# A change to a kernel

A Trainium2 kernel in raw Bass. Each change is traced through the code before it is run; then its result is given, and at the end why.

## The inputs

From the reference program:

~~~python
D_MODEL = 1024
BATCH = 1
SEQ = 512
DEPTH = 2
N_MIXERS = 2
N_LAYERS_A = (DEPTH + N_MIXERS - 1) // N_MIXERS
N_LAYERS_B = DEPTH // N_MIXERS
LRU_WIDTH = D_MODEL
LRU_HEADS = 4
LRU_HEAD_DIM = LRU_WIDTH // LRU_HEADS
CONV_WIDTH = 4
LRU_C = 8.0
MIN_RAD = 0.9
MAX_RAD = 0.999
POOL_WINDOWS = (2, 4, 8, 16)
POOL_GROUPS = len(POOL_WINDOWS)
POOL_GROUP_DIM = D_MODEL // POOL_GROUPS
D_FF = 4 * D_MODEL
N_MOD = 6
EPS = 1e-6
GRID_W = 64
HEAD_DIM = 64
NA_HEADS = 6
NA_WIN_H = 8
NA_WIN_W = 16
A_WIDTH = NA_HEADS * HEAD_DIM
MLA_HEADS = 6
MLA_Q_RANK = 256
MLA_KV_RANK = 128
MLA_NOPE = 64
MLA_ROPE = 32
MLA_QK = MLA_NOPE + MLA_ROPE
MLA_V = 64
B_WIDTH = MLA_HEADS * MLA_V
ROPE_THETA = 10000.0
Q_BLOCK = 128
CONV_GROUPS = 4
CONV_CH = CONV_GROUPS * HEAD_DIM
CONV_W = 3
C_WIDTH = CONV_CH
D_MIX = A_WIDTH + B_WIDTH + C_WIDTH
IN_SIZES = (A_WIDTH, A_WIDTH, A_WIDTH, MLA_Q_RANK, MLA_KV_RANK, MLA_ROPE, C_WIDTH, C_WIDTH, C_WIDTH)
IN_COLS = sum(IN_SIZES)
N_EXPERTS = 16
def setup_inputs(seed=0):
    out = dict(first_inputs(seed))
    for name, value in second_inputs(seed + 1).items():
        if name != "x":
            out[name + "_2"] = value
    return out
def setup_inputs(seed=0):
    import zlib
    import numpy as np
    out = dict(_drawn_inputs(seed))
    spreads = {}
    factors = {'lru_b_y': 3.88,
     'lru_b_in': 2.736,
     'lru_conv_b': 2.758,
     'lru_b_a': 8.0,
     'lru_b_x': 8.0,
     'lru_b_out': 3.597,
     'q_norm_a_2': 4.64,
     'k_norm_a_2': 5.401,
     'cq_norm_2': 4.184,
     'q_norm_b_2': 4.882,
     'k_norm_b_2': 4.885,
     'b_router_2': 5.633}
    for name, (base, spread) in spreads.items():
        noise = np.random.default_rng([zlib.crc32(name.encode()), seed]).standard_normal(out[name].shape)
        drawn = base * np.exp(spread * noise) if base else spread * noise
        out[name] = jnp.asarray(drawn.astype(out[name].dtype))
    for name, factor in factors.items():
        out[name] = (out[name] * factor).astype(out[name].dtype)
    return out
~~~

## The kernel

This version passes the check below. Parts that the changes do not touch are left out, as marked.

~~~python
from contextlib import ExitStack
import concourse.bass as bass
from concourse import mybir
F32 = mybir.dt.float32
U32 = mybir.dt.uint32
ACT = mybir.ActivationFunctionType
ALU = mybir.AluOpType
AX = mybir.AxisListType
P = 128
D = 1024
S = 512
KC = D // P
TC = S // P
FF = 4096
FC = FF // P
DEPTH = 2
EPS = 1e-6
WINDOWS = (2, 4, 8, 16)
PAD = 16
GRID = 64
NA_HEADS, HD = 6, 64
A_W = NA_HEADS * HD
RPB_H, RPB_W = 15, 31
TOEP = 2 * GRID - 1
B_HEADS, QK, NOPE, ROPE, VD = 6, 96, 64, 32, 64
QR, KVR = 256, 128
CONV = 256
EXPERTS, CAP, EFF = 16, 64, 1024
SLOT = 4096
GELU_C = 0.7978845608028654
VROWS = 35
DVE_LAYER = 173
ROW_A = dict(norm_mix_g=0, norm_ffn_g=16, lru_b_y=32, lru_b_in=40, lru_conv_w=48, lru_conv_b=80,
             lru_b_a=88, lru_b_x=96, lru_lambda=104, lru_b_out=112, pool_scale=120)
B_MOD, B_FINAL, B_C, B_ROWS = 0, 96, 104, 112
G_MIX, G_FFN, G_OUT, G_CQ, G_CKV, G_CONV, G_QA, G_KA = 0, 8, 16, 24, 26, 27, 33, 34
C_ID, C_FLIP, C_MASK, C_COS, C_SIN, C_INV, C_N = 0, 128, 256, 320, 384, 448, 512
class Chain:
    def __init__(self, eng, sem):
        self.eng, self.sem, self.n, self.loops = eng, sem, 0, []
    def value(self):
        v = self.n
        for reg, per in self.loops:
            v = reg * per + v
        return v
    def __call__(self, ins):
        self.n += 1
        ins.then_inc(self.sem, 1)
        self.eng.wait_ge(self.sem, self.value())
    def enter(self, reg, per):
        self.loops.append((reg, per))
        return self.n
    def leave(self, n0, count):
        reg, per = self.loops.pop()
        assert self.n - n0 == per, (self.n - n0, per)
        self.n = n0 + per * count
class Settle:
    def __init__(self, eng, sem):
        self.eng, self.sem = eng, sem
    def __call__(self):
        self.eng.sem_inc(self.sem, 1)
    def wait_ge(self, sem, value):
        self.eng.wait_ge(sem, value)
        if not isinstance(value, int):
            self()
def R1_IN(s, f):
    if s:
        return 16 * (f + 1)
    return 16 * (f + 1) + (112 if f >= 2 else 0) + (48 if f >= 7 else 0)
def one(ap):
    return ap.rearrange("p a n -> p (a n)")
def program(nc, a, out):
    with ExitStack() as ctx:
        def sb(name, shape, dt=F32):
            return ctx.enter_context(nc.sbuf_tensor(name, shape, dt))
        def sem(name):
            return ctx.enter_context(nc.semaphore(name))
        arena = sb("arena", [P, 50176])
        def at(lo, n, pat=None, **kw):
            v = arena[:, lo:lo + n]
            return v.rearrange(pat, **kw) if pat else v
        ps = ctx.enter_context(nc.psum_tensor("ps", [P, 8, 512], F32))
# ... lines 83 to 85 left out
        vrow = sb("vrow", [P, 3, P])
        vA = sb("vA", [P, P])
        vB = sb("vB", [P, B_ROWS])
        v2 = sb("v2", [P, DEPTH * VROWS])
        modc = sb("modc", [P, 96])
        small = sb("small", [P, 16, 8])
        qkg = sb("qkg", [P, 2, DEPTH, QK])
        wr = sb("wr", [P, DEPTH, KC, EXPERTS])
# ... lines 94 to 115 left out
        R = 32768
# ... lines 117 to 123 left out
        W = R + 11776
# ... lines 125 to 163 left out
        toep = nc.dram_tensor("toep", (DEPTH, NA_HEADS * RPB_H * TOEP), F32, kind="Internal").ap()
        xn_dram = nc.dram_tensor("xn_rows", (S, D), F32, kind="Internal").ap()
# ... lines 166 to 168 left out
        names = """const_in vecB_in vecA_in vec2_in x_in toep_zero rpb_in toep_out
          vec_T vec_cols xr_T x_done cond_t cond mod_sum mod_ps mod_cols
          sq_done ss_done inv_done rstd_done hn_part h_done
          lam lru_const
# ... lines 173 to 183 left out
        sm = {n: sem(n) for n in names}
# ... lines 185 to 192 left out
        F_FFN = ([3, 3, 3, 2], [8, 7, 7, 6])
        O_FFN = (0, 1)
        R1_FILLS = (12, 11, 11, 10)
        USES = [9, 9, 17, 17, 18, 18]
# ... lines 197 to 205 left out
            def fill(s, dst, src):
                if fills[s] >= 1:
                    sp.wait_ge(r1_used[s], fills[s])
                fills[s] += 1
                sp.dma_start(dst, src).then_inc(r1_in[s], 16)
            def k_rows(w, c0, c1, k0=0, k1=KC):
                return w.rearrange("(k p) n -> p k n", p=P)[:, k0:k1, c0:c1]
            def slot(s, k):
                return ring1[s].rearrange("p (k n) -> p k n", k=k)
# ... lines 215 to 233 left out
            def ffn(l):
                f0, o = F_FFN[l], O_FFN[l]
                settle()
                with sp.Fori(0, 2) as i:
                    for b in range(4):
                        s = (o + b) % 4
                        sp.wait_ge(r1_used[s], i + f0[s])
                        sp.dma_start(slot(s, KC), a["ffn_w1"][l].rearrange("(k p) n -> p k n", p=P)
                                     [:, :, bass.ds(i * 2048 + 512 * b, 512)]).then_inc(r1_in[s], 16)
                settle()
                with sp.Fori(0, 2) as i:
                    for b in range(4):
                        s = (o + b) % 4
                        sp.wait_ge(r1_used[s], i + (f0[s] + 2))
                        sp.dma_start(slot(s, FC), a["ffn_w2"][l].rearrange("(k p) n -> p k n", p=P)
                                     [:, :, bass.ds(i * 512 + P * b, P)]).then_inc(r1_in[s], 16)
# ... lines 250 to 275 left out
                def bias_tiles(h, i):
                    src = toep[bass.ds(l, 1), bass.ds(h * (RPB_H * TOEP), RPB_H * TOEP)]
                    for q in range(2):
                        view = bass.AP(src.tensor, src.offset + (1 - q) * TOEP, [[1, GRID], [1, 13 * TOEP + GRID]])
                        sp.dma_start(bias[i][q * GRID:(q + 1) * GRID].rearrange("p r n -> p (r n)")
                                     [:, 0:13 * TOEP + GRID], view).then_inc(bias_in[i], 16)
# ... lines 282 to 312 left out
                def half(e):
                    return e // 2 if isinstance(e, int) else pair_i
# ... lines 315 to 323 left out
        def _(act):
            settle = Settle(act, sm["settled"])
            def A(out, in_, *args, **kw):
                if settling:
                    settle()
                return nc.scalar.activation(out, in_, *args, **kw)
# ... lines 330 to 344 left out
            def second_vectors(l):
                o = l * VROWS
                for n, r, k in (("norm_mix_2", G_MIX, 8), ("norm_ffn_2", G_FFN, 8), ("out_norm_2", G_OUT, 8),
                                ("cq_norm_2", G_CQ, 2), ("ckv_norm_2", G_CKV, 1)):
                    act.dma_start(vrow[o + r:o + r + k, 2, :],
                                  a[n][l].rearrange("(r p) -> r p", p=P)).then_inc(sm["vec2_in"], 16)
                act.dma_start(vrow[o + G_CONV:o + G_CONV + 6, 2, :],
                              a["conv_w_2"][l].rearrange("w (r p) -> (w r) p", p=P)).then_inc(sm["vec2_in"], 16)
                for n, r in (("q_norm_a_2", G_QA), ("k_norm_a_2", G_KA)):
                    for i in range(2):
                        act.dma_start(vrow[o + r:o + r + 1, 2, HD * i:HD * i + HD],
                                      a[n][l:l + 1, :]).then_inc(sm["vec2_in"], 16)
            act.wait_ge(sm["vec_cols"], 1)
            A(small[:, 0, :], vB[:, B_C:B_C + 8], ACT.Tanh, scale=0.5).then_inc(sm["cond_t"], 1)
            for k in range(KC):
                act.wait_ge(sm["xr_T"], k + 1)
                A(xT[:, k, :], ps[:, k % 4, :], ACT.Copy).then_inc(sm["x_done"], 1)
            act.wait_ge(sm["vec_T"], 2)
            A(vA[:, :], ps[:, 4, 0:P], ACT.Copy).then_inc(sm["vec_cols"], 1)
            act.wait_ge(sm["vec_cols"], 2)
            A(small[:, 1, :], vA[:, 104:112], ACT.Abs).then_inc(sm["lam"], 1)
            act.wait_ge(sm["lam"], 1)
            A(small[:, 2, :], small[:, 1, :], ACT.Exp, scale=-1.0).then_inc(sm["lam"], 1)
            A(small[:, 3, :], vA[:, 88:96], ACT.Copy, scale=0.5).then_inc(sm["lru_const"], 1)
            A(small[:, 4, :], vA[:, 96:104], ACT.Copy, scale=0.5).then_inc(sm["lru_const"], 1)
            def second_tables():
                for l in range(DEPTH):
# ... lines 372 to 383 left out
            def norm(u):
                for k in range(KC):
                    act.wait_ge(sm["x_done"], 8 * u + k + 1)
                    A(squares[u][:, k, :], xT[:, k, :], ACT.Square).then_inc(sm["sq_done"], 1)
                act.wait_ge(sm["inv_done"], u + 1)
                A(tmp[1], tmp[0], ACT.Sqrt).then_inc(sm["rstd_done"], 1)
                if u == 4:
                    return
                l, g, sh = u // 2, 5 + u, (0, 3)[u % 2]
                for k in range(KC):
                    act.wait_ge(sm["hn_part"], 8 * u + k + 1)
                    dst = hp[:, k, PAD:] if u == 2 else hT[:, k, :]
                    A(dst, hT[:, k, :], ACT.Identity, scale=small[:, g, k:k + 1],
                      bias=modc[:, l * 48 + sh * 8 + k:l * 48 + sh * 8 + k + 1]).then_inc(sm["h_done"], 1)
            norm(0)
            second_tables()
            settling.append(1)
            with act.Fori(0, 2) as i:
                for b in range(4):
                    c, t = i * 4 + b, tmp[2 + b % 2]
                    act.wait_ge(sm["y_ps"], c + 1)
                    A(one(gelu_b[:, bass.ds(c, 1), :]), ps[:, b, :], ACT.Identity,
                      bias=vA[:, bass.ds(c + 32, 1)]).then_inc(sm["y_sb"], 1)
                    act.wait_ge(sm["y_sb"], c + 1)
                    A(t, one(gelu_b[:, bass.ds(c, 1), :]), ACT.Square).then_inc(sm["y_sq"], 1)
# ... lines 409 to 412 left out
            def x_in(c, b):
                act.wait_ge(sm["xi_ps"], c + 1)
                A(one(xr[:, bass.ds(c, 1), 3:515]), ps[:, b, :], ACT.Identity,
                  bias=vA[:, bass.ds(c + 40, 1)]).then_inc(sm["xi_sb"], 1)
            def gates(c, j):
                t, n0 = tmp[2 + j], c * 3
                act.wait_ge(sm["gate_ps"], c + 1)
                A(t, ps[:, 2 + 2 * j, :], ACT.Tanh, scale=0.5, bias=small[:, 3, bass.ds(c, 1)]).then_inc(sm["gate_act"], 1)
                act.wait_ge(sm["gate_act"], n0 + 1)
                A(one(xr[:, bass.ds(c, 1), 0:512]), t, ACT.Tanh, scale=small[:, 10, bass.ds(c, 1)],
                  bias=small[:, 10, bass.ds(c, 1)]).then_inc(sm["gate_act"], 1)
                act.wait_ge(sm["gate_free"], c + 1)
                A(tmp[4 + j], ps[:, 3 + 2 * j, :], ACT.Tanh, scale=0.5, bias=small[:, 4, bass.ds(c, 1)]).then_inc(sm["gate_act"], 1)
            act.wait_ge(sm["lru_const"], 3)
            for j in range(2):
# ... lines 428 to 442 left out
            def ffn(l):
                with act.Fori(0, 2) as i:
                    for b, j in ((b, j) for b in range(4) for j in range(4)):
                        c = i * 16 + (4 * b + j)
                        act.wait_ge(sm["f1_ps"], c + (l * 32 + 1))
                        if j == 3:
                            act.sem_inc(r1_used[(O_FFN[l] + b) % 4], 1)
                        act.wait_ge(sm["u_free"], c + (l * 32 + 3))
                        A(tmp[2 + j % 2], ps[:, j, :], ACT.Relu).then_inc(sm["relu_done"], 1)
# ... lines 452 to 463 left out
                def norm2(w):
                    for t in range(TC):
                        if w == 1:
                            act.wait_ge(sm["x_added"], l * 8 + (2 * t + 2))
                        A(xn[:, t, :], x_tok[:, t, :], ACT.Square, accum_out=st[:, t:t + 1]).then_inc(sm["n_ss"], 1)
                    act.wait_ge(sm["n_inv"], l * 2 + (w + 1))
                    A(st[:, 8:12], st[:, 4:8], ACT.Sqrt).then_inc(sm["n_rstd"], 1)
                    for k in range(KC):
                        act.wait_ge(sm["xt_ps"], l * 16 + (8 * w + k + 1))
                        A(hnT[:, k, :], ps[:, 4 + k % 2, :], ACT.Copy,
                          scale=gain[:, (G_MIX, G_FFN)[w] + k:(G_MIX, G_FFN)[w] + k + 1]).then_inc(sm["hn_ready"], 1)
# ... lines 475 to 480 left out
                def head_root(i):
                    act.wait_ge(sm["qk_ss"], l * 2 + (i + 1))
                    A(st[:, 48:96], st[:, 48:96], ACT.Sqrt).then_inc(sm["qk_r"], 1)
# ... lines 484 to 510 left out
                def stage(kind, p, dp, steps):
                    for i in steps:
                        act.wait_ge(sm["st_T"], l * 18 + p * (2, 4)[kind] + ((0, 6)[kind] + (2, 4)[kind] * dp + i + 1))
                        if kind == 0:
                            for rows, h in ((slice(0, P), 0),) if i == 0 else ((slice(0, HD), 0), (slice(HD, P), 1)):
                                ins = A((qT, kT)[i][rows, h, :], ps[rows, 4 + i, :], ACT.Copy,
                                        scale=gain[rows, G_QA + i:G_QA + i + 1])
                            ins.then_inc(sm["st_copied"], 1)
                        else:
                            A((qT, kT)[i // 2][0:QK, i % 2, :], ps[0:QK, 4 + i % 2, :], ACT.Copy).then_inc(sm["st_copied"], 1)
                    if steps[-1] == (1, 3)[kind]:
                        act.sem_inc(sm["stage_free"], 1)
# ... lines 523 to 568 left out
        def _(dve):
            V = nc.vector
# ... lines 571 to 578 left out
            dve.wait_ge(sm["cond_t"], 1)
            cond = small[:, 13, :]
            chain(V.scalar_tensor_tensor(small[:, 14, :], small[:, 0, :], 1.0, vB[:, B_C:B_C + 8], add, mul))
            V.tensor_scalar(cond, small[:, 14, :], 0.5, None, mul).then_inc(sm["cond"], 1)
            dve.wait_ge(sm["cond"], 1)
            for j in range(2):
                for half in range(2):
                    dve.wait_ge(r1_in[2 * j + half], 16)
                    w = ring1[2 * j + half].rearrange("p (k n) -> p k n", k=4)
                    for kk in range(4):
                        k = 4 * half + kk
                        if k == 0:
                            ins = V.tensor_scalar(acc0[j], w[:, kk, :], cond[:, 0:1], None, mul)
                        else:
                            ins = V.scalar_tensor_tensor(acc0[j], w[:, kk, :], cond[:, k:k + 1], acc0[j], mul, add)
                        if kk == 3:
                            ins.then_inc(r1_used[2 * j + half], 1)
                            dve.wait_ge(r1_used[2 * j + half], 1)
                        else:
                            chain(ins)
            def mod_columns(n):
                l, j = divmod(n, 6)
                dve.wait_ge(sm["mod_ps"], n + 1)
                V.tensor_tensor(modc[:, 8 * n:8 * n + 8], ps[:, 7, 8 * n:8 * n + 8], vB[:, 8 * n:8 * n + 8], add) \
                    .then_inc(sm["mod_cols"], 1)
                if j in (1, 4):
                    dve.wait_ge(sm["mod_cols"], n + 1)
                    u = 2 * l + (j == 4)
                    g = (0, 16)[j == 4] + 8 * l
                    V.scalar_tensor_tensor(small[:, 5 + u, :], modc[:, 8 * n:8 * n + 8], 1.0, vA[:, g:g + 8], add, mul) \
                        .then_inc(sm["gain_done"], 1)
            def mean_square(u):
                dve.wait_ge(sm["ss_done"], u + 1)
                chain(V.tensor_scalar(tmp[0], ps[:, 6, :], 1.0 / D, EPS, mul, add))
                V.reciprocal(tmp[0], tmp[0]).then_inc(sm["inv_done"], 1)
            def norm(u):
                if u not in (0, 2):
                    mean_square(u)
                dve.wait_ge(sm["rstd_done"], u + 1)
                for k in range(KC):
                    if u < 4:
                        V.tensor_tensor(hT[:, k, :], xT[:, k, :], tmp[1], mul).then_inc(sm["hn_part"], 1)
                    else:
                        V.scalar_tensor_tensor(hT[:, k, :], xT[:, k, :], vB[:, B_FINAL + k:B_FINAL + k + 1],
                                               tmp[1], mul, mul).then_inc(sm["fin_done"], 1)
            mean_square(0)
            dve.wait_ge(sm["vec_cols"], 2)
            dve.wait_ge(sm["lam"], 2)
            e, z, z2, q = small[:, 2, :], small[:, 11, :], small[:, 12, :], small[:, 14, :]
            chain(V.tensor_scalar(z, e, 2.0, None, add))
            chain(V.reciprocal(z, z))
            chain(V.tensor_tensor(z, z, e, mul))
            chain(V.tensor_tensor(z2, z, z, mul))
            chain(V.tensor_scalar(q, z2, 1.0 / 15, None, mul))
            for n in (13, 11, 9, 7, 5, 3):
                chain(V.scalar_tensor_tensor(q, q, 1.0 / n, z2, add, mul))
            chain(V.scalar_tensor_tensor(q, q, 1.0, z, add, mul))
            chain(V.tensor_scalar(z2, vA[:, 104:112], -1.0, 0.0, mul, ALU.max))
            chain(V.scalar_tensor_tensor(z, q, 2.0, z2, mul, add))
            V.tensor_scalar(small[:, 10, :], z, -2.0, None, mul).then_inc(sm["lru_const"], 1)
            mod_columns(0)
            mod_columns(1)
            dve.wait_ge(sm["gain_done"], 1)
            V.memset(xr[:, :, 0:3], 0.0)
            norm(0)
            with dve.Fori(0, 2) as i:
                n0 = chain.enter(i, 4)
                for b in range(4):
                    c, t = i * 4 + b, tmp[2 + b % 2]
                    g = one(gelu_b[:, bass.ds(c, 1), :])
                    dve.wait_ge(sm["y_sq"], c + 1)
                    chain(V.tensor_scalar(t, t, 0.044715, 1.0, mul, add))
                    V.tensor_tensor(t, t, g, mul).then_inc(sm["y_arg"], 1)
                    dve.wait_ge(sm["y_tanh"], c + 1)
                    V.scalar_tensor_tensor(g, t, 1.0, g, add, mul)
                chain.leave(n0, 2)
            mod_columns(2)
            dve.wait_ge(sm["vec_T"], 3)
            V.tensor_copy(v2[:, :], ps[:, 4, 0:DEPTH * VROWS]).then_inc(sm["vec_cols"], 1)
            def conv(c):
                dve.wait_ge(sm["xi_sb"], c + 1)
                o = one(xc[:, bass.ds(c, 1), :])
                chain(V.tensor_scalar(o, one(xr[:, bass.ds(c, 1), 0:512]), vA[:, bass.ds(c + 48, 1)],
                                      vA[:, bass.ds(c + 80, 1)], mul, add))
                for w in range(1, 4):
                    ins = V.scalar_tensor_tensor(o, one(xr[:, bass.ds(c, 1), w:w + 512]), vA[:, bass.ds(c + (48 + 8 * w), 1)],
                                                 o, mul, add)
                    if w < 3:
                        chain(ins)
                    else:
                        ins.then_inc(sm["conv_done"], 1)
            def recur(h, j):
                c = h * 2 + j
                T = one(xr[:, bass.ds(c, 1), 0:512])
                v = one(gate_v[:, bass.ds(c, 1), :])
                dve.wait_ge(sm["gate_ps"], h * 2 + 2)
                dve.wait_ge(sm["gate_act"], c * 3 + 3)
                V.scalar_tensor_tensor(v, tmp[4 + j], 1.0, one(xc[:, bass.ds(c, 1), :]), add, mul) \
                    .then_inc(sm["gate_free"], 1)
                dve.wait_ge(sm["gate_free"], c + 3)
                chain(V.tensor_scalar(tmp[0], T, -1.0, 1.0, mul, add))
                chain(V.reciprocal(tmp[0], tmp[0]))
                V.tensor_tensor(v, v, tmp[0], mul)
                chain(V.scalar_tensor_tensor(one(xc[:, bass.ds(c, 1), :]), T, 1.0, tmp[0], add, mul))
                V.tensor_scalar(T, T, -1.0, 1e-30, mul, ALU.max).then_inc(sm["neg_done"], 1)
            conv(0)
            conv(1)
            with dve.Fori(0, 2) as h:
                n0 = chain.enter(h, 12)
                conv(h * 2 + 2)
                conv(h * 2 + 3)
                dve.wait_ge(sm["conv_done"], h * 2 + 4)
                recur(h, 0)
                recur(h, 1)
                chain.leave(n0, 2)
            mod_columns(3)
            conv(6)
            conv(7)
            dve.wait_ge(sm["conv_done"], 8)
            for h in (2, 3):
                recur(h, 0)
                recur(h, 1)
            mod_columns(4)
            with dve.Fori(0, KC) as c:
                n0 = chain.enter(c, 2)
                h, v = one(xr[:, bass.ds(c, 1), 0:512]), one(gate_v[:, bass.ds(c, 1), :])
                dve.wait_ge(sm["sqrt_done"], c + 1)
                chain(V.tensor_tensor(v, v, h, mul))
                chain(V.tensor_tensor_scan(h, one(xc[:, bass.ds(c, 1), :]), v, 0.0, mul, add))
                V.scalar_tensor_tensor(one(hT[:, bass.ds(c, 1), :]), h, 0.5, one(gelu_b[:, bass.ds(c, 1), :]), mul, mul).then_inc(sm["z_done"], 1)
                chain.leave(n0, KC)
            for c in range(KC):
                dve.wait_ge(sm["wo_ps"], c + 1)
                t = tmp[2 + c % 2]
                chain(V.tensor_scalar(t, ps[:, c % 4, :], vA[:, 112 + c:113 + c], modc[:, 16 + c:17 + c], add, mul))
                V.tensor_tensor(xT[:, c, :], xT[:, c, :], t, add).then_inc(sm["x_done"], 1)
            for s in (1, 2):
                dve.sem_inc(r1_used[s], 1)
            def ffn(l):
                with dve.Fori(0, 8) as i:
                    for j in range(4):
                        c = i * 4 + j
                        dve.wait_ge(sm["relu_done"], c + (32 * l + 1))
                        V.tensor_tensor(one(u2[:, bass.ds(c, 1), :]), tmp[2 + j % 2], ps[:, j, :], mul).then_inc(sm["u_free"], 1)
                if l == 0:
                    mod_columns(6)
                    mod_columns(7)
                    mod_columns(8)
                else:
                    mod_columns(11)
                    dve.wait_ge(sm["mod_cols"], 12)
                with dve.Fori(0, 2) as i:
                    for b in range(4):
                        c = i * 4 + b
                        x = one(xT[:, bass.ds(c, 1), :])
                        dve.wait_ge(sm["f2_ps"], c + (8 * l + 1))
                        dve.sem_inc(r1_used[(O_FFN[l] + b) % 4], 1)
                        V.scalar_tensor_tensor(x, ps[:, b, :], modc[:, bass.ds(c + (48 * l + 40), 1)], x, mul, add) \
                            .then_inc(sm["x_done"], 1)
            mod_columns(5)
            norm(1)
            ffn(0)
            mean_square(2)
            chain(V.tensor_tensor(small[:, 9, :], modc[:, 64:72], vA[:, 120:128], mul))
            V.memset(hp[:, :, 0:PAD], 0.0)
            for i in range(2):
                V.memset(pw[i][:, :, 0:PAD], 0.0)
            norm(2)
            mod_columns(9)
            mod_columns(10)
            for g, win in enumerate(WINDOWS):
                dve.wait_ge(sm["h_done"], 16 + 2 * g + 2)
                if g >= 1:
                    dve.wait_ge(sm["pool_done"], g)
                src = x0 = hp[:, 2 * g:2 * g + 2, :]
                w, n = 1, 0
                while w < win:
                    dst = pw[n % 2]
                    chain(V.tensor_tensor(dst[:, :, PAD:], src[:, :, PAD:], src[:, :, PAD - w:PAD + S - w], add))
                    src, w, n = dst, 2 * w, n + 1
                inv = const[:, C_INV + 16 * g:C_INV + 16 * g + 16].unsqueeze(1).to_broadcast([P, 2, 16])
                V.scalar_tensor_tensor(hT[:, 2 * g:2 * g + 2, 16:], src[:, :, PAD + 16:], 1.0 / win,
                                       x0[:, :, PAD + 16:], mul, sub)
                chain(V.tensor_tensor(src[:, :, PAD:PAD + 16], src[:, :, PAD:PAD + 16], inv, mul))
                V.tensor_tensor(hT[:, 2 * g:2 * g + 2, 0:16], src[:, :, PAD:PAD + 16], x0[:, :, PAD:PAD + 16], sub) \
                    .then_inc(sm["pool_done"], 1)
            for c in range(KC):
                dve.wait_ge(sm["wp_ps"], c + 1)
                V.scalar_tensor_tensor(xT[:, c, :], ps[:, c % 4, :], small[:, 9, c:c + 1], xT[:, c, :], mul, add) \
                    .then_inc(sm["x_done"], 1)
            dve.sem_inc(r1_used[0], 1)
            norm(3)
            ffn(1)
            norm(4)
            for t in range(TC):
                for half in range(2):
                    n = 2 * t + half
                    dve.wait_ge(sm["fin_T"], n + 1)
                    ins = V.tensor_copy(x_tok[:, t, 512 * half:512 * half + 512], ps[:, n % 4, :])
                    ins.then_inc(sm["fin_copied"], 1)
            dve.wait_ge(sm["fin_copied"], 8)
            chain(V.memset(st[:, 156:157], 0.0))
            V.tensor_copy(st[:, 157:158], st[:, 156:157]).then_inc(sm["x_ready"], 16)
            with dve.Fori(0, DEPTH) as l:
                c0 = chain.enter(l, DVE_LAYER)
                gain = st[:, 96:96 + VROWS]
                def norm2(w):
                    dve.wait_ge(sm["n_ss"], l * 8 + (4 * w + 4))
                    chain(V.tensor_scalar(st[:, 4:8], st[:, 0:4], 1.0 / D, EPS, mul, add))
                    V.reciprocal(st[:, 4:8], st[:, 4:8]).then_inc(sm["n_inv"], 1)
                    dve.wait_ge(sm["n_rstd"], l * 2 + (w + 1))
                    for t in range(TC):
                        V.tensor_scalar(xn[:, t, :], x_tok[:, t, :], st[:, 8 + t:9 + t], None, mul).then_inc(sm["xn_done"], 1)
                norm2(0)
                dve.wait_ge(sm["proj_copied"], l * 16 + 16)
                chain(V.tensor_tensor(p3sq, p3[:, :, 0:384], p3[:, :, 0:384], mul))
                V.tensor_reduce(st[:, 16:20], p3sq[:, :, 0:QR], AX.X, add)
                chain(V.tensor_reduce(st[:, 20:24], p3sq[:, :, QR:], AX.X, add))
                V.tensor_scalar(st[:, 16:20], st[:, 16:20], 1.0 / QR, EPS, mul, add)
                chain(V.tensor_scalar(st[:, 20:24], st[:, 20:24], 1.0 / KVR, EPS, mul, add))
                V.reciprocal(st[:, 16:24], st[:, 16:24]).then_inc(sm["c_ss"], 1)
                dve.wait_ge(sm["c_r"], l + 1)
                for t in range(TC):
                    V.tensor_scalar(p3[:, t, 0:QR], p3[:, t, 0:QR], st[:, 24 + t:25 + t], None, mul)
                    V.tensor_scalar(p3[:, t, QR:384], p3[:, t, QR:384], st[:, 28 + t:29 + t], None, mul).then_inc(sm["c_normed"], 1)
                for h in range(B_HEADS):
                    ins = V.tensor_copy(kb[:, :, h, NOPE:], p3[:, :, 384:416])
                ins.then_inc(sm["kr_copied"], 1)
# ... lines 807 to 865 left out
                        def out_tile(i):
                            hh, t = divmod(i, 4)
                            dve.wait_ge(sm["o_ps"], n + (i + 1))
                            if kind == 0:
                                dst = one(qk[:, t:t + 1, bass.ds(p * 128 + 64 * hh, 64)])
                            else:
                                dst = one(qb[:, t, bass.ds(p * 2 + hh, 1), 0:VD])
                            V.tensor_scalar(dst, ps[:, 6 + i % 2, 0:64], st[:, 144 + i:145 + i], None, mul) \
                                .then_inc(sm["o_done"], 1)
# ... lines 875 to 985 left out
        def _(pe):
# ... lines 987 to 999 left out
            tr(ps[:, 4, 0:P], vrow[:, 0, :], ident).then_inc(sm["vec_T"], 1)
            def mod_sum(n):
                src = acc0[n] if n < 2 else mod_acc[n % 2]
                if n >= 1:
                    pe.wait_ge(sm["mod_cols"], n)
                if n < 2:
                    pe.wait_ge(r1_used[2 * n + 1], 1)
                else:
                    pe.wait_ge(sm["mod_sum"], n - 1)
                for k in range(KC):
                    ins = mm(ps[:, 7, 8 * n + k:8 * n + k + 1], src[:, P * k:P * k + P], ones[:, 0:1], start=True, stop=True)
                ins.then_inc(sm["mod_ps"], 1)
            def norm(u):
                for k in range(KC):
                    pe.wait_ge(sm["sq_done"], 8 * u + k + 1)
                    ins = mm(ps[:, 6, :], ones[:, :], squares[u][:, k, :], start=(k == 0), stop=(k == KC - 1))
                ins.then_inc(sm["ss_done"], 1)
            def dense(name, slots, fill, u, freed, base=0):
                if u is None:
                    pe.wait_ge(r1_in[slots[0]], 16 * (fill + 1))
                    w = ring1[slots[0]].rearrange("p (k n) -> p k n", k=KC)
                    for k in range(KC):
                        pe.wait_ge(sm["z_done"], k + 1)
                        for c in range(4):
                            ins = mm(ps[:, c, :], w[:, k, P * c:P * c + P], hT[:, k, :], start=(k == 0), stop=(k == KC - 1))
                            if k == KC - 1:
                                ins.then_inc(sm[name], 1)
                for c in range(4 if u is None else 0, KC):
                    s = slots[c // 4]
                    if c % 4 == 0:
                        pe.wait_ge(r1_in[s], 16 * (fill + 1))
                    if c >= 4:
                        pe.wait_ge(sm[freed], base + c - 3)
                    w = ring1[s].rearrange("p (k n) -> p k n", k=KC)
                    for k in range(KC):
                        if c == 0:
                            pe.wait_ge(sm["h_done"], 8 * u + k + 1)
                        ins = mm(ps[:, c % 4, :], w[:, k, P * (c % 4):P * (c % 4) + P], hT[:, k, :],
                                 start=(k == 0), stop=(k == KC - 1))
                    ins.then_inc(sm[name], 1)
            norm(0)
            mod_sum(0)
            mod_sum(1)
            dense("y_ps", (0, 1), 1, 0, "y_sb")
            mod_sum(2)
            n = DEPTH * VROWS
            pe.wait_ge(sm["vec2_in"], 16 * DEPTH * 10)
            tr(ps[:, 4, 0:n], vrow[0:n, 2, :], ident[0:n, 0:n]).then_inc(sm["vec_T"], 1)
            pe.wait_ge(sm["y_sb"], 8)
            pe.wait_ge(sm["vec_cols"], 3)
            def x_in(c):
                s = 2 + c // 4
                if c % 4 == 0:
                    pe.wait_ge(r1_in[s], 32)
                if c >= 2:
                    pe.wait_ge(sm["xi_sb"], c - 1)
                w = ring1[s].rearrange("p (k n) -> p k n", k=KC)
                for k in range(KC):
                    ins = mm(ps[:, c % 2, :], w[:, k, P * (c % 4):P * (c % 4) + P], hT[:, k, :],
                             start=(k == 0), stop=(k == KC - 1))
                ins.then_inc(sm["xi_ps"], 1)
            wg = ring1[0].rearrange("p (g h i n) -> p g h i n", g=2, h=4, i=2)
            def gates(c):
                h, j = divmod(c, 2)
                if c == 0:
                    pe.wait_ge(r1_in[0], R1_IN(0, 2))
                pe.wait_ge(sm["conv_done"], 2 * h + 2)
                if c >= 2:
                    pe.wait_ge(sm["gate_act"], 3 * (c - 1))
                for g in range(2):
                    for i in range(2):
                        ins = mm(ps[:, 2 + 2 * (c % 2) + g, :], wg[:, g, h, i, P * j:P * j + P], xc[:, 2 * h + i, :],
                                 start=(i == 0), stop=(i == 1))
                ins.then_inc(sm["gate_ps"], 1)
            x_in(0)
            x_in(1)
            for h in range(4):
                for j in range(2):
                    if h < 3:
                        x_in(2 * h + 2 + j)
                for j in range(2):
                    gates(2 * h + j)
                if h == 1:
                    mod_sum(3)
            mod_sum(4)
            pe.wait_ge(sm["gate_act"], 24)
            dense("wo_ps", (1, 2), 2, None, "x_done", 8)
            def ffn(l):
                f0, o = F_FFN[l], O_FFN[l]
                def first(i):
                    for b in range(4):
                        s = (o + b) % 4
                        pe.wait_ge(r1_in[s], i * 16 + R1_IN(s, f0[s]))
                        w = ring1[s].rearrange("p (k n) -> p k n", k=KC)
                        for j in range(4):
                            pe.wait_ge(sm["u_free"], i * 16 + (32 * l + 4 * b + j + 1))
                            for k in range(KC):
                                if b == 0 and j == 0:
                                    pe.wait_ge(sm["h_done"], 8 * (2 * l + 1) + k + 1)
                                ins = mm(ps[:, j, :], w[:, k, P * j:P * j + P], hT[:, k, :], start=(k == 0), stop=(k == KC - 1))
                            ins.then_inc(sm["f1_ps"], 1)
                if l == 0:
                    first(0)
                    mod_sum(6)
                    first(1)
                    mod_sum(7)
                    mod_sum(8)
                else:
                    with pe.Fori(0, 2) as i:
                        first(i)
                    mod_sum(11)
                pe.wait_ge(sm["u_free"], 32 * l + 36)
                with pe.Fori(0, 2) as i:
                    for b in range(4):
                        s = (o + b) % 4
                        pe.wait_ge(r1_in[s], i * 16 + R1_IN(s, f0[s] + 2))
                        pe.wait_ge(sm["x_done"], i * 4 + (16 + 16 * l + b - 3))
                        w = ring1[s].rearrange("p (k n) -> p k n", k=FC)
                        for f in range(FC):
                            ins = mm(ps[:, b, :], w[:, f, :], u2[:, f, :], start=(f == 0), stop=(f == FC - 1))
                        ins.then_inc(sm["f2_ps"], 1)
            mod_sum(5)
            norm(1)
            ffn(0)
            norm(2)
            mod_sum(9)
            mod_sum(10)
            pe.wait_ge(r1_in[0], R1_IN(0, 7))
            wp = ring1[0][:, 0:2048].rearrange("p (g i n) -> p g i n", g=4, i=2)
            for c in range(KC):
                g, j = divmod(c, 2)
                pe.wait_ge(sm["pool_done"], g + 1)
                if c >= 4:
                    pe.wait_ge(sm["x_done"], 24 + c - 3)
                for i in range(2):
                    ins = mm(ps[:, c % 4, :], wp[:, g, i, P * j:P * j + P], hT[:, 2 * g + i, :], start=(i == 0), stop=(i == 1))
                ins.then_inc(sm["wp_ps"], 1)
            norm(3)
            ffn(1)
            norm(4)
            for t in range(TC):
                for half in range(2):
                    n = 2 * t + half
                    if n >= 4:
                        pe.wait_ge(sm["fin_copied"], n - 3)
                    for k in range(4):
                        pe.wait_ge(sm["fin_done"], 4 * half + k + 1)
                        ins = tr(ps[:, n % 4, P * k:P * k + P], hT[:, 4 * half + k, P * t:P * t + P], ident)
                    ins.then_inc(sm["fin_T"], 1)
            pe.wait_ge(sm["gains_in"], 16 * 8)
            with pe.Fori(0, DEPTH) as l:
                def norm2(w):
                    pe.wait_ge(sm["xn_done"], l * 8 + (4 * w + 4))
                    for k in range(KC + w):
                        if k >= 2:
                            pe.wait_ge(sm["hn_ready"], l * 16 + (8 * w + k - 1))
                        if k < KC:
                            for t in range(TC):
                                ins = tr(ps[:, 4 + k % 2, P * t:P * t + P], xn[:, t, P * k:P * k + P], ident)
                            ins.then_inc(sm["xt_ps"], 1)
                        if w == 1 and k >= 1:
                            pe.wait_ge(sm["hn_ready"], l * 16 + (8 + k))
                            ins = mm(ps[0:EXPERTS, 6, :], wr_l[:, k - 1, :], hnT[:, k - 1, :], start=(k == 1), stop=(k == KC))
                    if w == 1:
                        ins.then_inc(sm["lg_ps"], 1)
                def landed(s, n):
                    pe.wait_ge(r2_in[s], l * R2_IN[s] + 16 * n)
                def used(s, name, value):
                    pe.wait_ge(sm[name], value)
                    pe.sem_inc(r2_used[s], 1)
                norm2(0)
                pe.wait_ge(sm["hn_ready"], l * 16 + 8)
                for j in range(4):
                    n = 384 if j < 3 else 416
# ... lines 1174 to 1238 left out
                    def scores(i):
                        hh, t = divmod(i, 4)
                        if kind == 0:
                            q, k = qT[:, 0], kT[:, hh]
                        else:
                            q, k = (x[0:QK, hh] for x in (qT, kT))
                        mm(ps[:, i % 2, :], q[:, P * t:P * t + P], k, start=True, stop=True).then_inc(sm["s_ps"], 1)
# ... lines 1246 to 1313 left out
                with pe.Fori(0, EXPERTS // 2) as i:
                    for b in range(2):
# ... lines 1316 to 1321 left out
                        pe.wait_ge(sm["xs_ready"], n + 1)
                        def halves(bank, lhs, s, first, last):
                            if s < 2 or s >= 6:
                                r2 = l * R2_IN[s] + i * 16 + R2_BASE[s]
                            else:
                                r2 = l * R2_IN[s] + i * 32 + (16 * b + R2_BASE[s])
                            pe.wait_ge(r2_in[s], r2)
                            wv = ring2[s].rearrange("p (k n) -> p k n", k=4)
                            for k in range(4):
                                for half in range(2):
                                    ins = mm(ps[CAP * half:CAP * half + CAP, bank, :], lhs(k), wv[:, k, 512 * half:512 * half + 512],
                                             start=(first and k == 0), stop=(last and k == 3))
                            return ins
                        for m, (bank, name) in enumerate(((2 * b, "g_ps"), (2 * b + 1, "u_ps"))):
# ... lines 1336 to 1351 left out
        def _(pool):
            G = nc.gpsimd
            waits = Settle(pool, sm["settled"])
            chain = Chain(waits, sm["pool_step"])
            mul, add = ALU.mult, ALU.add
            cond = small[:, 13, :]
            waits.wait_ge(sm["cond"], 1)
            def mod_blocks(l, j0, pairs, done):
                with pool.Fori(0, pairs) as i:
                    n0 = chain.enter(i, 28)
                    for b in range(2):
                        n = 6 * l + j0 + b
                        col = i * (2 * D) + (j0 + b) * D
                        def load(k):
                            pool.dma_start(mod_in[k % 2], a["w_mod"][l][P * k:P * k + P, bass.ds(col, D)]) \
                                .then_inc(mod_in_s[k % 2], 16)
# ... lines 1368 to 1370 left out
                        for k in range(KC):
# ... lines 1372 to 1378 left out
                            if k > 0:
# ... lines 1380 to 1382 left out
                                else:
                                    ins.then_inc(sm["mod_sum"], 1)
                    chain.leave(n0, pairs)
            mod_blocks(0, 2, 2, 0)
# ... lines 1387 to 1407 left out
                def gather(e, b, k):
                    G.tensor_copy(get_c[b][:, :], get_i[0:CAP, e:e + 1] if isinstance(e, int) else get_i[0:CAP, bass.ds(e, 1)]) \
                        .then_inc(sm["get_col"], 1)
                    waits.wait_ge(sm["get_col"], k)
                    G.indirect_dma_start(out=xg[b][0:CAP], out_offset=None, in_=xn_dram,
                                         in_offset=bass.IndirectOffsetOnAxis(ap=get_c[b][:, 0:1], axis=0)).then_inc(got[b], 16)
                def scatter(e, b):
                    n = l * 16 + e
                    G.tensor_copy(put_c[b][:, :], put_i[:, e:e + 1] if isinstance(e, int) else put_i[:, bass.ds(e, 1)]) \
                        .then_inc(sm["put_col"], 1)
                    waits.wait_ge(sm["put_col"], n + 1)
                    waits.wait_ge(sm["ye_done"], n + 1)
                    G.indirect_dma_start(out=out_rows, out_offset=bass.IndirectOffsetOnAxis(ap=put_c[b][:, 0:1], axis=0),
                                         in_=ye[b], in_offset=None, compute_op=add).then_inc(put[b], 16)
                def scattered(e, b):
                    waits.wait_ge(put[b], l * 128 + 16 + (e - b) * 8)
                    pool.sem_inc(sm["put_free"], 1)
# ... lines 1425 to 1435 left out
def constants():
# ... lines 1437 to 1441 left out
    col = GRID - 1 - p % GRID
    first = np.clip(col - 8, 0, GRID - 16)
    j = np.arange(GRID)
    c[:, C_MASK:C_MASK + GRID] = np.where((j >= first[:, None]) & (j < first[:, None] + 16), 0, -1e30)
    half = ROPE // 2
    inv = np.float32(10000.0) ** (-np.arange(half, dtype=np.float32) / np.float32(half))
# ... lines 1448 to 1454 left out
_INS = ["x", "c", "w_mod", "b_mod", "norm_mix_g", "norm_ffn_g", "lru_w_y", "lru_b_y", "lru_w_in", "lru_b_in",
# ... lines 1456 to 1460 left out
def kernel(**inputs):
# ... lines 1462 to 1466 left out
    for name in _INS:
        arr = np.ascontiguousarray(inputs[name])
        arrays[f"in_{name}"] = arr
        aps[name] = nc.dram_tensor(f"in_{name}", arr.shape, mybir.dt.from_np(arr.dtype), kind="ExternalInput").ap()
    arrays["consts"] = constants()
    aps["consts"] = nc.dram_tensor("consts", (P, C_N), F32, kind="ExternalInput").ap()
    out = nc.dram_tensor("out", (1, S, D), F32, kind="ExternalOutput").ap()
# ... lines 1474 to 1477 left out
~~~

## The check

Each version is built for the chip and then run in the instruction-level simulator with its race detector on. The run must end, and the outputs must be finite and agree with the reference within bounds. A version can fail by a data race, a semaphore race, a deadlock, NaN or inf, wrong values, a read of memory that it has not written, or a refusal by the build. The simulator fills memory that was never written with NaN and refuses most reads of bytes that still belong to an earlier tile.

## Change 1, to the kernel above

~~~diff
--- before.py
+++ after.py
@@ -612,7 +612,7 @@
                 chain(V.tensor_scalar(tmp[0], ps[:, 6, :], 1.0 / D, EPS, mul, add))
                 V.reciprocal(tmp[0], tmp[0]).then_inc(sm["inv_done"], 1)
             def norm(u):
-                if u not in (0, 2):
+                if u >= 3:
                     mean_square(u)
                 dve.wait_ge(sm["rstd_done"], u + 1)
                 for k in range(KC):
@@ -698,7 +698,6 @@
             for h in (2, 3):
                 recur(h, 0)
                 recur(h, 1)
-            mod_columns(4)
             with dve.Fori(0, KC) as c:
                 n0 = chain.enter(c, 2)
                 h, v = one(xr[:, bass.ds(c, 1), 0:512]), one(gate_v[:, bass.ds(c, 1), :])
@@ -721,9 +720,10 @@
                         dve.wait_ge(sm["relu_done"], c + (32 * l + 1))
                         V.tensor_tensor(one(u2[:, bass.ds(c, 1), :]), tmp[2 + j % 2], ps[:, j, :], mul).then_inc(sm["u_free"], 1)
                 if l == 0:
+                    mod_columns(5)
                     mod_columns(6)
                     mod_columns(7)
-                    mod_columns(8)
+                    dve.wait_ge(sm["mod_cols"], 8)
                 else:
                     mod_columns(11)
                     dve.wait_ge(sm["mod_cols"], 12)
@@ -735,17 +735,19 @@
                         dve.sem_inc(r1_used[(O_FFN[l] + b) % 4], 1)
                         V.scalar_tensor_tensor(x, ps[:, b, :], modc[:, bass.ds(c + (48 * l + 40), 1)], x, mul, add) \
                             .then_inc(sm["x_done"], 1)
-            mod_columns(5)
+            mean_square(1)
+            mod_columns(4)
             norm(1)
             ffn(0)
             mean_square(2)
-            chain(V.tensor_tensor(small[:, 9, :], modc[:, 64:72], vA[:, 120:128], mul))
             V.memset(hp[:, :, 0:PAD], 0.0)
             for i in range(2):
                 V.memset(pw[i][:, :, 0:PAD], 0.0)
             norm(2)
+            mod_columns(8)
             mod_columns(9)
-            mod_columns(10)
+            dve.wait_ge(sm["mod_cols"], 10)
+            chain(V.tensor_tensor(small[:, 9, :], modc[:, 64:72], vA[:, 120:128], mul))
             for g, win in enumerate(WINDOWS):
                 dve.wait_ge(sm["h_done"], 16 + 2 * g + 2)
                 if g >= 1:
@@ -767,6 +769,7 @@
                 V.scalar_tensor_tensor(xT[:, c, :], ps[:, c % 4, :], small[:, 9, c:c + 1], xT[:, c, :], mul, add) \
                     .then_inc(sm["x_done"], 1)
             dve.sem_inc(r1_used[0], 1)
+            mod_columns(10)
             norm(3)
             ffn(1)
             norm(4)
@@ -1081,7 +1084,6 @@
                     gates(2 * h + j)
                 if h == 1:
                     mod_sum(3)
-            mod_sum(4)
             pe.wait_ge(sm["gate_act"], 24)
             dense("wo_ps", (1, 2), 2, None, "x_done", 8)
             def ffn(l):
@@ -1100,10 +1102,10 @@
                             ins.then_inc(sm["f1_ps"], 1)
                 if l == 0:
                     first(0)
+                    mod_sum(5)
                     mod_sum(6)
                     first(1)
                     mod_sum(7)
-                    mod_sum(8)
                 else:
                     with pe.Fori(0, 2) as i:
                         first(i)
@@ -1118,12 +1120,12 @@
                         for f in range(FC):
                             ins = mm(ps[:, b, :], w[:, f, :], u2[:, f, :], start=(f == 0), stop=(f == FC - 1))
                         ins.then_inc(sm["f2_ps"], 1)
-            mod_sum(5)
             norm(1)
+            mod_sum(4)
             ffn(0)
             norm(2)
+            mod_sum(8)
             mod_sum(9)
-            mod_sum(10)
             pe.wait_ge(r1_in[0], R1_IN(0, 7))
             wp = ring1[0][:, 0:2048].rearrange("p (g i n) -> p g i n", g=4, i=2)
             for c in range(KC):
@@ -1134,6 +1136,7 @@
                 for i in range(2):
                     ins = mm(ps[:, c % 4, :], wp[:, g, i, P * j:P * j + P], hT[:, 2 * g + i, :], start=(i == 0), stop=(i == 1))
                 ins.then_inc(sm["wp_ps"], 1)
+            mod_sum(10)
             norm(3)
             ffn(1)
             norm(4)
~~~

### Trace

1. The hunks, in the order of the diff.
- DVE `norm(u)`: the guard becomes `u >= 3`, so norm(1) no longer calls `mean_square(1)`. Touches tmp[0], bank 6, `inv_done`.
- DVE: `mod_columns(4)` is removed before the scan loop. Touches bank 7, modc 32:40, small[:,6].
- DVE `ffn(0)`: columns 5, 6, 7 replace 6, 7, 8, and a wait for `mod_cols` 8 is added.
- DVE before norm(1): `mod_columns(5)` gives way to `mean_square(1)` and `mod_columns(4)`. The small[:,9] product moves behind norm(2), columns 8 and 9, and a wait for `mod_cols` 10.
- DVE before norm(3): `mod_columns(10)` is added.
- PE: `mod_sum(4)` leaves its place after the gates; in `ffn(0)` sums 5 and 6 follow `first(0)` and 7 follows `first(1)`.
- PE: `mod_sum(4)` now follows norm(1), 8 and 9 follow norm(2), and 10 follows the wp loop.

2. Are the statistics still computed once for each u? u=0 and u=2 keep their explicit calls, u=1 gains one, and u=3 and u=4 are covered by `u >= 3`. The new `mean_square(1)` waits `ss_done` 2, which the PE's norm(1) raises on its last matmul, before `mod_sum(4)`. The DVE then raises `inv_done` 2, ACT passes `act.wait_ge(sm["inv_done"], u + 1)` and raises `rstd_done` 2. No cycle lies here.

3. Column 4 at its new place. PE `mod_sum(4)` waits `mod_cols` 4 and `mod_sum` 3. Columns 0 to 3 have run by then, the last of them after the gate loop, so the first wait is met. The Pool side's own throttle in `mod_blocks` is partly left out and is not guessed at. `mod_columns(4)` waits `mod_ps` 5, raised by that sum, and brings `mod_cols` to 5. Bank 7 is written by the PE and read by the DVE on the two sides of `mod_ps`, while bank 6 serves the norm, so the two do not share a bank.

4. Question: can ACT read small[:,6] in norm(1) before its gain instruction has finished? For j=4 that instruction increments only `gain_done`, and no wait on `gain_done` 2 is printed here. ACT reads after `act.wait_ge(sm["hn_part"], 8 * u + k + 1)`, and `hn_part` 9 comes from a later DVE instruction. The Trainium skill's PSUM page calls the VectorE queue strict FIFO, and its VectorE page has the next operation start only once the pipe has drained. It warns that this does not make a same-engine read-after-write safe, but the reader here is ACT, behind a later DVE instruction's completion increment. The same scheme carries `kr_copied`, raised only by the last of six copies. The suspicion closes on the `hn_part` wait. The shift, modc 24:32, is column 3 and older.

5. The DVE loop of `ffn(0)`: `with dve.Fori(0, 8) as i` with four j gives 32 trips, waiting `relu_done` 1, 2, ... 16, 17, ... 32. `relu_done` is raised by ACT after `act.wait_ge(sm["f1_ps"], c + (l * 32 + 1))`, so `relu_done` 17 needs `f1_ps` 17. `mod_columns(5)` stands after this loop in DVE program order.

6. The PE side of `ffn(0)`. `first(0)` runs b=0..3 and j=0..3, which is 16 increments of `f1_ps`, ending at 16. Its `u_free` waits run to 16, and ACT and the DVE can serve them. Next comes `mod_sum(5)`: it waits `mod_cols` 5, which column 4 supplied before norm(1). Given the Pool's sum, it passes and raises `mod_ps` to 6.

7. Then `mod_sum(6)` runs `pe.wait_ge(sm["mod_cols"], n)` with n = 6. The sixth increment belongs to `mod_columns(5)`, since columns 0 to 4 gave five. Could another instruction raise `mod_cols`? `mod_columns` adds exactly one for each n, its own inner wait for j in (1, 4) expects n + 1, and the wait for 12 after column 11 matches twelve such increments. So none is expected from elsewhere.

8. Following the wait by hand: PE stands at `mod_cols` 6 with `f1_ps` at 16. ACT has done c = 0..15 and stands at `f1_ps` 17. The DVE has done i = 0..3 and at i = 4, j = 0 waits `relu_done` 17. `mod_columns(5)` lies beyond trips 16 to 31 of that loop, and those trips need `first(1)`, which stands after `mod_sum(6)` on PE. PE waits on the DVE, the DVE on ACT, and ACT on PE. Could the PE reorder past the wait? The TensorE page keeps MATMULs in program order; only LDWEIGHTS is pulled ahead. The cycle stands.

9. Does the kernel's previous order close the same way? There column 5 ran before norm(1), so `mod_cols` was already 6 when the PE reached `mod_sum(6)`, and `mod_sum(7)` came only after `first(1)`. The shift by one column removes exactly that slack, so the old order does not excuse the new one.

10. Remaining places, briefly. With columns 5 to 7 complete, `mod_cols` would be 8, covering modc 40:48 for the residual, the shift at 48:56 and the gain from column 7 for norm(2). The product reads modc 64:72, column 8, behind the wait for 10. `mod_sum(8)` waits `mod_cols` 8, and `mod_sum(9)` waits 9 from `mod_columns(8)`, which follows the DVE's norm(2) without needing wp. Column 10 needs `mod_cols` 10, and `mean_square(3)` follows it, so its gain precedes norm(3). These orders are consistent but are reached only after `ffn(0)`.

11. Weighing: no earlier race was found, since the new gain read closes on the `hn_part` wait. The three-engine cycle of step 8 does not depend on timing: fixed program orders and counts decide it. The forecast is that the run stops midway through the first `ffn(0)`, with PE held at `mod_cols` 6, ACT at `f1_ps` 17 and the DVE at `relu_done` 17.

Verdict before the run: it deadlocks (chance of passing: 2 in 100).

### Result

The version deadlocked.

~~~text
DeadlockException: Deadlock detected!
simulate(): machine quiescent with 5 timeline(s) still parked — deadlock:
  Core 0: ACT waits for PE, PE waits for DVE, DVE waits for ACT.
  The program has branches, so an instruction said to be still to come may never run.
  Core 0: ACT is stuck at I-1008 (RegisterAlu, just before kernel.py:329): f1_ps (Sem140) is 16 and must be >= 17. PE I-4506 (Matmult, kernel.py:1101) would add 1, but comes 17 instructions after I-4480, where PE is stuck; 31 more instructions would add to it.
  Core 0: PE is stuck at I-4480 (EventSemaphore, just before kernel.py:1013): mod_cols (Sem116) is 5 and must be >= 6. DVE I-2567 (TensorTensor, kernel.py:602) would add 1, but comes 13 instructions after I-7772, where DVE is stuck; 6 more instructions would add to it.
  Core 0: DVE is stuck at I-7772 (FusedRegOps, just before kernel.py:721): relu_done (Sem141) is 16 and must be >= 17. ACT I-1010 (Activation, kernel.py:329) adds 1 on each pass of its loop, and ACT is stuck in that loop at I-1008; 31 more instructions would add to it.
  Core 0: PL is stuck at I-7121 (EventSemaphore, just before kernel.py:1377): mod_ps (Sem115) is 6 and must be >= 7. PE I-4488 (Matmult, kernel.py:1013) would add 1, but comes 8 instructions after I-4480, where PE is stuck; 5 more instructions would add to it.
  Core 0: SP is stuck at I-7654 (FusedRegOps, just before kernel.py:248): ring1_used0 (Sem230) is 4 and must be >= 5. ACT I-1024 (EventSemaphore, just before kernel.py:329) adds 1 on each pass of its loop, and ACT is stuck in that loop at I-1008; 4 more instructions would add to it.
~~~

## Trying a fix

Step 8 found this fault: PE holds `mod_cols` at 5 of 6, ACT `f1_ps` and DVE `relu_done` at 16 of 17. The repair must run `mod_sum(6)` after `first(1)`, since `mod_columns(5)` follows all 32 DVE trips; the column placement then stays as changed.

~~~diff
--- before.py
+++ after.py
@@ -1104,6 +1104,6 @@
                     first(0)
                     mod_sum(5)
+                    first(1)
                     mod_sum(6)
-                    first(1)
                     mod_sum(7)
                 else:
~~~

With `first(1)` ahead, `f1_ps` reaches 32, the DVE loop ends and `mod_columns(5)` finds `mod_ps` at 6. Sums 6 and 7 then alternate with their columns, so `mod_cols` reaches 8 before the residual loop. Columns 8 to 11 keep matching counts. The remaining risk is the left-out Pool throttle or buffer overlap, or a race that the deadlock hid in norm(2) or the pooling; both look unlikely. Chance of passing: 90 in 100.

The patched version passed the check.

The run confirms that the swap ends the ring in `ffn(0)` and that the later column order completes; it was not run on a chip. The patch cures the fault. It gives up issuing `mod_sum(6)` between the two `first` halves; `mod_sum(5)` stays there, and the rest of the change is kept. The printed lines show no second place to mend. The other hunks passed together and were not tested one by one.

## Why change 1 failed

The deciding rule comes from the code: a wait is met only by increments its counterpart can still reach. Before the change, column 5 ran ahead of norm(1), so the wait in `mod_sum(6)` needed nothing from behind the DVE's loop.

A chip would hang too (not run): the Trainium skill's hang page lists unsatisfiable semaphore waits as a cause, and its TensorE page keeps matmuls in program order.

The trace in hindsight. Steps 5 to 8 decided it and hold; the message gives the same three pairs as step 8. Step 4 overstates the VectorE page, which also says that a next operation that is not held starts before the pipe has drained.

The gain doubt of step 4 lies before the stop, and the patched version keeps that order without a reported race; this settles it for the simulator only. The orders of step 10 were not reached in the failing run, and the patched version shares them and ran to the end. Step 10 is too wide in one point: `mod_cols` at 8 does not cover the gain from column 7, since the gain instruction comes after that increment and raises only `gain_done`; ACT reads that gain in norm(2) behind `hn_part` 17, as in step 4. Step 3 left the Pool's throttle open because `mod_blocks` is partly left out; the message shows PL parked behind PE and not a member of the ring.

To carry over. When a step that answers another engine's count is moved behind a loop, check that the other engine does not wait for that count before issuing work the loop still needs; here, list for each `mod_sum(n)` where `mod_columns(n - 1)` stands relative to the `first` halves.
